# A change to a kernel

A Trainium2 kernel in raw Bass. Each change is traced through the code before it is run; then its result is given, and at the end why.

## The inputs

From the reference program:

~~~python
D_MODEL = 1024
BATCH = 1
SEQ = 512
DEPTH = 2
CHUNK = 64
N_MIXERS = 2
N_A = (DEPTH + 1) // 2
N_B = DEPTH // 2
N_HEADS_A = 16
HEAD_DIM_A = D_MODEL // N_HEADS_A
Q_BLOCK = 128
D_RNN = D_MODEL
N_BLOCKS_B = 8
BLOCK_B = D_RNN // N_BLOCKS_B
CONV_B = 4
LRU_C = 8.0
D_FF = 2816
CONV_F = 3
D_PLE = 256
LN_EPS = 1e-5
ALPHA = (2.0 * DEPTH) ** 0.25
BETA = (8.0 * DEPTH) ** -0.25
kernel_name = "fox_rglru_deepnorm_convffn_hybrid"
~~~

The reference program's inputs, by name, type and shape:

~~~text
x: float32 [1, 512, 1024]
p: float32 [2, 1, 512, 256]
a_w_in: float32 [1, 1024, 3088]
a_b_f: float32 [1, 16]
a_w_out: float32 [1, 1024, 1024]
b_w_in: float32 [1, 1024, 2048]
b_conv_w: float32 [1, 4, 1024]
b_conv_b: float32 [1, 1024]
b_w_a: float32 [1, 8, 128, 128]
b_b_a: float32 [1, 8, 128]
b_w_i: float32 [1, 8, 128, 128]
b_b_i: float32 [1, 8, 128]
b_lam: float32 [1, 1024]
b_w_out: float32 [1, 1024, 1024]
f_w_up: float32 [2, 1024, 5632]
f_conv_w: float32 [2, 3, 5632]
f_conv_b: float32 [2, 5632]
f_w_down: float32 [2, 2816, 1024]
ln1_g: float32 [2, 1024]
ln1_b: float32 [2, 1024]
ln2_g: float32 [2, 1024]
ln2_b: float32 [2, 1024]
ple_w: float32 [2, 256, 1024]
ple_gate_w: float32 [2, 1024, 1024]
ple_gate_b: float32 [2, 1024]
~~~

## The kernel

This version passes the check below. Parts that the changes do not touch are left out, as marked.

~~~python
from contextlib import ExitStack
import concourse.bass as bass
from concourse import mybir
F32 = mybir.dt.float32
F32R = mybir.dt.float32r
BF16 = mybir.dt.bfloat16
ALU = mybir.AluOpType
ACT = mybir.ActivationFunctionType
AX_X = mybir.AxisListType.X
P = 128
SEQ = 512
D_MODEL = 1024
DEPTH = 2
HEADS = 16
HEAD_DIM = D_MODEL // HEADS
D_FF = 2816
D_PLE = 256
CONV_F = 3
CONV_B = 4
LN_EPS = 1e-5
ALPHA = (2.0 * DEPTH) ** 0.25
KT = D_MODEL // P
FT = D_FF // P
PAIRS = HEADS // 2
QT = SEQ // P
UNIT = KT * P
TOGETHER = 5
OUT_TOGETHER = (5, 7)
SHIFT_TILES = 3
SLOTS = 4
TURN_AT = 2
FIRST_AT = (1, 1, 4, 5, 6)
SECOND_AT = (0, 0, 2, 3, 4)
PARTS_AT = 5
PLE_AT = (0, 1, 3)
MASKED = -3.0e38
LOG1P_TERMS = [1.0 / (2 * n + 1) for n in range(9)]
COLS = {}
def _columns():
    at = 0
    for layer in range(DEPTH):
        for name, n in (("ln1_g", KT), ("ln1_b", KT), ("ln2_g", KT), ("ln2_b", KT), ("gate_b", KT),
                        ("conv", 2 * FT * (CONV_F + 1))):
            COLS[name, layer] = at
            at += n
    for name, n in (("rg_conv", KT * (CONV_B + 1)), ("rg_ba", KT), ("rg_bi", KT), ("rg_lam", KT)):
        COLS[name] = at
        at += n
    return at
N_COLS = _columns()
class Phase:
    def __init__(self, slots, iters, widths, first, filled, lead):
        self.slots, self.iters, self.widths, self.first, self.filled, self.lead = (
            slots, iters, widths, first, filled, lead)
    def unit(self, i, r):
        return i * len(self.slots) + (self.first + r)
    def fills(self, i, r):
        s = self.slots[r]
        return i * self.slots.count(s) + (self.filled[s] + self.slots[:r + 1].count(s))
    def slot_free(self, i, r):
        return i * len(self.slots) + (self.first + r + 1 + SLOTS - self.lead[r])
    def done(self, i, r):
        return i * len(self.slots) + (self.first + r + 1 + SLOTS)
def plan():
    whole = [UNIT]
    down = [8 * P, 7 * P, 7 * P]
# ... lines 67 to 75 left out
        before, at = list(filled), first
        for _ in range(iters):
# ... lines 78 to 85 left out
def hybrid_trunk_kernel(nc, xT, pT, w_square, w_down, w_forget, b_forget, w_lru, columns, outT):
    phases = plan()
    with ExitStack() as ctx:
        def sem(name):
            return ctx.enter_context(nc.semaphore(name))
        start = (nc.sbuf_base + 63) // 64 * 64
        size = 207 * 1024
        ctx.enter_context(nc.sbuf_tensor("arena", [P, size // 4], F32))
        at = [start]
        def place(name, shape, dt, where=None):
            n = 4 if dt != BF16 else 2
            for k in shape[1:]:
                n *= k
            n = (n + 63) // 64 * 64
            where = at if where is None else where
            t = nc.alloc_sbuf_tensor_at(name, shape, dt, offset=where[0])
            where[0] += n
            assert where[0] <= start + size, name
            return t
# ... lines 105 to 109 left out
        w_hi = place("w_hi", [P, SLOTS, UNIT], F32R)
        w_lo = place("w_lo", [P, SLOTS, UNIT], F32R)
        cols = place("cols", [P, N_COLS], F32)
        mean_of = place("mean_of", [P, P], F32)
# ... lines 114 to 118 left out
        less_shift = place("less_shift", [P, 1], F32)
# ... lines 120 to 122 left out
        squares = part_total
        shift = place("shift", [P, SEQ], F32)
        dist = place("dist", [P, 2, SEQ], F32)
        total = place("total", [P, SEQ], F32)
# ... lines 127 to 137 left out
        mix_hi = place("mix_hi", [P, KT, SEQ], F32R, a)
# ... lines 139 to 170 left out
        banks = [ctx.enter_context(nc.psum_tensor(f"bank{n}", [P, SEQ], F32)) for n in range(8)]
        c_dram = nc.dram_tensor("forget_rows", (HEADS, SEQ), F32, kind="Internal").ap()
# ... lines 173 to 188 left out
        part_sum, shift_done, shift_ready, parts_ready, sum_ready, mean_done, var_done, var_ready = (
            sem(n) for n in ("part_sum", "shift_done", "shift_ready", "parts_ready", "sum_ready", "mean_done",
                             "var_done", "var_ready"))
# ... lines 192 to 206 left out
        def tail(widths, r):
            return sum(widths[:r % 3])
        def one(t, m):
            return t[:, m, :] if isinstance(m, int) else t[:, bass.ds(m, 1), :].rearrange("p a n -> p (a n)")
        def next_tiles(r):
            return ((), (0,), (1,), (2, 3))[r]
# ... lines 213 to 245 left out
        def _(pool):
# ... lines 247 to 264 left out
            for ph in phases.values():
                with pool.Fori(0, ph.iters) as i:
                    for r, s in enumerate(ph.slots):
# ... lines 268 to 271 left out
                        pool.drain()
                        pool.tensor_scalar(w_hi[:, s, 0:w], stage[:, s, 0:w], 1.0, 0.0, ALU.mult, ALU.add)
                        pool.drain()
                        pool.tensor_tensor(w_lo[:, s, 0:w], stage[:, s, 0:w], w_hi[:, s, 0:w].bitcast(F32),
                                           ALU.subtract).then_inc(unit_split, 1)
        @block.tensor
        def _(pe):
            pe.sem_inc(unit_used, SLOTS)
            def unit_ready(ph, i, r):
                pe.wait_ge(unit_split, ph.done(i, r))
            def three(out, s, c, m_hi, m_lo, first, last):
                pe.matmul(out, w_hi[:, s, c:c + P], m_hi, start=first, stop=False)
                pe.matmul(out, w_hi[:, s, c:c + P], m_lo, start=False, stop=False)
                return pe.matmul(out, w_lo[:, s, c:c + P], m_hi, start=False, stop=last)
            def whole_tile(ph, i, r, bank, hi, lo, beside={}):
                unit_ready(ph, i, r)
                for k in range(KT):
                    if k - 1 in beside:
                        beside[k - 1]()
                    mm = three(banks[bank][:], ph.slots[r], k * P, hi[:, k, :], lo[:, k, :], k == 0, k == KT - 1)
                mm.then_inc(unit_used, 1)
            def norm_shift(n):
                pe.wait_ge(part_sum, n + 1)
                pe.matmul(banks[6][:], shift_of[:], part_total[:], start=True, stop=True).then_inc(shift_done, 1)
            def token_sums(c, src, weights, start, stop):
                for t in range(QT):
                    mm = pe.matmul(banks[6][:, c + t:c + t + 1], src[:, t * P:(t + 1) * P], weights,
                                   start=start and t == 0, stop=stop, skip_group_check=True)
                return mm
            def norm_parts(n):
                pe.wait_ge(parts_ready, n + 1)
                pe.matmul(banks[7][:], mean_of[:], total[:], start=True, stop=False)
                token_sums(0, shift, less_shift[:], True, False)
                token_sums(0, total, mean_of[:, 0:1], False, False)
                token_sums(QT, squares, mean_of[:, 0:1], False, False)
            def norm_mean(n):
                pe.wait_ge(sum_ready, n + 1)
                pe.matmul(banks[7][:], mean_of[:], x[:, KT - 1, :], start=False, stop=True).then_inc(mean_done, 1)
                token_sums(0, x[:, KT - 1, :], mean_of[:, 0:1], False, True)
            def norm_square(n):
                pe.wait_ge(square_done, (n + 1) * KT)
                token_sums(QT, dist[:, (KT - 1) % 2, :], mean_of[:, 0:1], False, True).then_inc(var_done, 1)
            def norm_spread(n):
                for t in range(QT):
                    pe.wait_ge(diag_ready, n * QT + t + 1)
                    mm = pe.matmul(banks[6][:, t * P:(t + 1) * P], mean_of[:], dist[:, 0, t * P:(t + 1) * P],
                                   start=True, stop=True, skip_group_check=True)
                mm.then_inc(spread_done, 1)
            pe.wait_ge(inputs_loaded, 64)
            pe.wait_ge(consts_set, 1)
            for k in range(KT):
                mm = pe.matmul(banks[0][0:HEADS, :], wf[:, k, :], x[:, k, :], start=(k == 0), stop=(k == KT - 1))
            mm.then_inc(fg_done, 1)
            qkv = phases["qkv"]
            S_AT = [(3, 384), (4, 0), (3, 0), (2, 0)]
            def project(j, r, bank, beside={}):
                whole_tile(qkv, j, r, bank, x_hi, x_lo, beside)
            def scores(j, h):
                pe.wait_ge(exp_ready, j * 8 + (h * 4))
                if h == 0:
                    pe.wait_ge(q_read, j + 1)
                    pe.wait_ge(kv_read, j * 2 + 2)
                    pe.wait_ge(row_loaded, j * 16 + 16)
                for t in (3, 2, 0, 1):
                    bank, c = S_AT[t]
                    w = (t + 1) * P
                    pe.matmul(banks[bank][:, c:c + w], q_ext[0:HEAD_DIM + 1, h, t * P:(t + 1) * P],
                              k_ext[0:HEAD_DIM + 1, h, 0:w], start=True, stop=False, skip_group_check=True)
                    mm = pe.matmul(banks[bank][:, c + w - P:c + w], ident_bf[:], mask_bf[:], start=False,
                                   stop=True, skip_group_check=True)
                mm.then_inc(s_done, 1)
            PT_AT = [(5, 0), (6, 0), (5, 0), (5, 256)]
            def turn_probs(j, h, step):
                if step == 0:
                    pe.wait_ge(probs_ready, j * 2 + (h + 1))
                pe.wait_ge(pt_read, j * 6 + (h * 3 + max(step, 1)))
                for kt in ((0,), (1,), (2, 3))[step]:
                    bank, c = PT_AT[kt]
                    for t in range(kt, QT):
                        a0 = (t * (t + 1) // 2 + kt) * P
                        mm = pe.transpose(banks[bank][:, c + (t - kt) * P:c + (t - kt + 1) * P],
                                          probs[:, h, a0:a0 + P], ident[:])
                mm.then_inc(pt_done, 1)
            def sum_values(j, h, tiles):
                if h == 0 and tiles[0] == 0:
                    pe.wait_ge(vt_read, j + 1)
                for kt in tiles:
                    w, c0 = (QT - kt) * P, sum(QT - t for t in range(kt)) * P
                    pe.wait_ge(pt_read, j * 6 + (h * 3 + min(kt, 2) + 2))
                    mm = pe.matmul(banks[7][h * HEAD_DIM:(h + 1) * HEAD_DIM, kt * P:SEQ],
                                   v_tok[:, kt, h * HEAD_DIM:(h + 1) * HEAD_DIM], probs_t[:, c0:c0 + w],
                                   start=(kt == 0), stop=(kt == QT - 1), skip_group_check=True)
                if tiles[-1] == QT - 1:
                    mm.then_inc(pv_done, 1)
            def turn_values(j):
                pe.wait_ge(kv_read, j * 2 + 2)
                pe.wait_ge(o_read, j + 1)
                for t in range(QT):
                    mm = pe.transpose(banks[7][:, t * P:(t + 1) * P], v_chan[:, t * P:(t + 1) * P], ident[:])
                mm.then_inc(vt_done, 1)
            def head(j, h, at):
                steps = (lambda: turn_probs(j, h, 0), lambda: turn_probs(j, h, 1),
                         lambda: turn_probs(j, h, 2), lambda: sum_values(j, h, (0, 1)),
                         lambda: sum_values(j, h, (2, 3)))
                beside = {}
                for k, step in zip(at, steps):
                    beside.setdefault(k, []).append(step)
                return {k: (lambda todo=todo: [step() for step in todo]) for k, todo in beside.items()}
# ... lines 380 to 393 left out
            EARLY_OUT = [(k, r) for r in range(3) for k in range(KT - 1)]
            def early_out(r, beside):
                unit_ready(phases["out0"], 0, r)
                for k, _ in EARLY_OUT[:KT - 1]:
                    if r == 0:
                        pe.wait_ge(mix_lo_ready, k + 1)
                    three(banks[r][:], phases["out0"].slots[r], k * P, mix_hi[:, k, :], mix_lo[:, k, :],
                          k == 0, False)
                    if k in beside:
                        beside[k]()
            scores(PAIRS - 1, 0)
            pe.wait_ge(kv_read, PAIRS * 2)
            early_out(0, {TURN_AT: lambda: turn_values(PAIRS - 1)})
            scores(PAIRS - 1, 1)
            early_out(1, head(PAIRS - 1, 0, FIRST_AT))
            pe.wait_ge(exp_ready, PAIRS * 8)
            early_out(2, head(PAIRS - 1, 1, SECOND_AT))
            def square_phase(name, hi, lo, ready, count, together, between=None, bank_free=None, started=(),
                             beside_last={}):
                ph = phases[name]
                for r in range(4):
                    unit_ready(ph, 0, r)
                    pe.wait_ge(tile_read[name], r + 1)
                steps = [(k, r) for k in range(together) for r in range(4)]
                steps += [(k, r) for r in range(4) for k in range(together, KT)]
                steps = [step for step in steps if step not in started]
                waited = set()
                for k, r in steps:
                    if k == 0 and bank_free is not None:
                        bank_free(r)
                    if k not in waited:
                        waited.add(k)
                        pe.wait_ge(ready, count + k + 1)
                    mm = three(banks[r][:], ph.slots[r], k * P, hi[:, k, :], lo[:, k, :], k == 0, k == KT - 1)
                    if k == KT - 1:
                        mm.then_inc(unit_used, 1)
                if between is not None:
                    between()
                with pe.Fori(1, ph.iters) as i:
                    for r in range(4):
                        pe.wait_ge(tile_read[name], i * 4 + (r + 1))
                        whole_tile(ph, i, r, r, hi, lo, beside_last if r == 3 else {})
            def down_tile(name, layer, i, half, beside=None):
                ph = phases[name]
                pe.wait_ge(tile_read[name], i * 2 + (half + 1))
                k = 0
                for part in range(3):
                    r = half * 3 + part
                    unit_ready(ph, i, r)
                    for c in range(ph.widths[r] // P):
                        if k >= FT - 4:
                            pe.wait_ge(h_lo_ready, layer * FT + 2 + k + 1)
                        mm = three(banks[half][:], ph.slots[r], c * P, h_hi[:, k, :], h_lo[:, k, :],
                                   k == 0, k == FT - 1)
                        k += 1
                    mm.then_inc(unit_used, 1)
                    if part == 1 and beside is not None:
                        beside()
            def down_rounds(name, layer, a, b):
                with pe.Fori(a, b) as i:
                    for half in range(2):
                        down_tile(name, layer, i, half)
            def ple_tiles(name, layer, a, b):
                ph = phases[name]
                for m in range(a, b):
                    r, c = m // 4, m % 4
                    if c == 0:
                        unit_ready(ph, 0, r)
                    pe.wait_ge(p_lo_ready, (layer + 1) * 2)
                    if m >= 4:
                        pe.wait_ge(tile_read[name], m - 3)
                    for k in range(2):
                        mm = three(banks[2 + m % 4][:], ph.slots[r], (c * 2 + k) * P, p_hi[:, k, :], p_lo[:, k, :],
                                   k == 0, k == 1)
                    mm.then_inc(emb_done, 1)
                    if c == 3:
                        pe.wait_ge(emb_done, layer * KT + m + 1)
                        pe.sem_inc(unit_used, 1)
                if b == KT:
                    pe.wait_ge(tile_read[name], KT - 2)
            def rest_of_layer(layer):
                square_phase(f"out{layer}", mix_hi, mix_lo, mix_lo_ready, layer * KT,
                             OUT_TOGETHER[layer], lambda: norm_shift(2 * layer), rg_bank_free if layer else None, () if layer else EARLY_OUT,
                             {PARTS_AT: lambda: norm_parts(2 * layer)})
                norm_mean(2 * layer)
                norm_square(2 * layer)
                norm_spread(2 * layer)
                square_phase(f"up{layer}", x_hi, x_lo, x_lo_ready, (layer * 3 + 1) * KT, TOGETHER)
                pe.wait_ge(tile_read[f"up{layer}"], 4 + 2 * FT - 2)
                down_rounds(f"down{layer}", layer, 0, KT // 4)
                norm_shift(2 * layer + 1)
                down_rounds(f"down{layer}", layer, KT // 4, KT // 2 - 1)
                down_tile(f"down{layer}", layer, KT // 2 - 1, 0)
                down_tile(f"down{layer}", layer, KT // 2 - 1, 1, lambda: norm_parts(2 * layer + 1))
                ple_tiles(f"ple{layer}", layer, 0, PLE_AT[0])
                norm_mean(2 * layer + 1)
                ple_tiles(f"ple{layer}", layer, PLE_AT[0], PLE_AT[1])
                norm_square(2 * layer + 1)
                ple_tiles(f"ple{layer}", layer, PLE_AT[1], PLE_AT[2])
                norm_spread(2 * layer + 1)
                ple_tiles(f"ple{layer}", layer, PLE_AT[2], KT)
                square_phase(f"gate{layer}", x_hi, x_lo, x_lo_ready, (layer * 3 + 2) * KT, TOGETHER)
            def rg_bank_free(r):
                pe.wait_ge((rg_x_read, rg_g_read)[r // 2], KT + 1 + r % 2)
            rest_of_layer(0)
            rg = phases["rg"]
            pe.sem_inc(rg_gates, 2)
            def rg_gate_products(i, half):
                pe.wait_ge(rg_conv, i * 2 + (half + 1))
                pe.wait_ge(lru_w_loaded[half], (i + 1) * 16)
                pe.wait_ge(rg_sig, i * 2 + (half + 1))
                pe.matmul(banks[4 + half * 2][:], w_ai[:, half, 0:P], conv_x[:, half, :], start=True, stop=True)
                pe.matmul(banks[5 + half * 2][:], w_ai[:, half, P:2 * P], conv_x[:, half, :], start=True,
                          stop=True).then_inc(rg_gates, 1)
            def rg_round(i, first):
                for r in range(4):
                    if first:
                        pe.wait_ge(tile_read["gate0"], 4 + KT - 3 + r)
                    if r == 0 and first:
                        pe.wait_ge(x_lo_ready, 3 * KT + 1)
                    pe.wait_ge((rg_x_read, rg_g_read)[r // 2], i * 2 + (r % 2 + 1))
                    whole_tile(rg, i, r, r, next_hi, next_lo,
                               {k: (lambda k=k: pe.wait_ge(x_lo_ready, 3 * KT + k + 2)) for k in range(KT - 1)}
                               if first and r == 0 else {})
                    if r == 2:
                        rg_gate_products(i, 0)
                        rg_gate_products(i, 1)
            rg_round(0, True)
            with pe.Fori(1, rg.iters) as i:
                rg_round(i, False)
            rest_of_layer(1)
        @block.vector
        def _(dve):
            def log1p_twice(q, e, den, q2, acc):
                dve.tensor_scalar(den, e, 2.0, None, ALU.add)
                dve.drain()
                dve.reciprocal(q2, den)
                dve.drain()
                dve.tensor_tensor(q, e, q2, ALU.mult)
                dve.drain()
                dve.tensor_tensor(q2, q, q, ALU.mult)
                dve.drain()
                dve.tensor_scalar(acc, q2, LOG1P_TERMS[-1], None, ALU.mult)
                dve.drain()
                for c in LOG1P_TERMS[-2:0:-1]:
                    dve.scalar_tensor_tensor(acc, acc, c, q2, ALU.add, ALU.mult)
                    dve.drain()
                dve.scalar_tensor_tensor(acc, acc, LOG1P_TERMS[0], q, ALU.add, ALU.mult)
                dve.drain()
            def norm_tile(n, m):
                xm = x[:, m, :]
                dve.tensor_tensor(dist[:, m % 2, :], xm, shift[:], ALU.subtract).then_inc(dist_ready, 1)
            def layer_norm(n, layer, g):
                dve.wait_ge(mean_done, n + 1)
                dve.tensor_tensor(x[:, 0, :], x[:, 0, :], banks[7][:], ALU.subtract)
                dve.wait_ge(var_done, n + 1)
                dve.tensor_copy(norm_stat[:, 0:QT], banks[6][:, 0:QT])
                dve.drain()
                dve.tensor_tensor(norm_stat[:, 0:QT], banks[6][:, 0:QT], norm_stat[:, 0:QT], ALU.mult)
                dve.drain()
                dve.tensor_tensor(norm_stat[:, QT:2 * QT], banks[6][:, QT:2 * QT], norm_stat[:, 0:QT],
                                  ALU.subtract).then_inc(var_ready, 1)
                dve.wait_ge(dev_ready, n + 1)
                dve.reciprocal(norm_stat[:, 0:QT], norm_stat[:, QT:2 * QT])
                dve.drain()
                for t in range(QT):
                    dve.tensor_scalar(dist[:, 0, t * P:(t + 1) * P], ident[:], norm_stat[:, t:t + 1],
                                      float(D_MODEL), ALU.mult, ALU.mult).then_inc(diag_ready, 1)
                dve.wait_ge(spread_done, n + 1)
                for m in range(KT + 1):
                    if m < KT:
                        c = COLS[g, layer] + m
                        dve.scalar_tensor_tensor(x[:, m, :], x[:, m, :], cols[:, c:c + 1], banks[6][:],
                                                 ALU.mult, ALU.mult).then_inc(scaled, 1)
                    if m < KT - 1:
                        dve.tensor_tensor(x[:, m + 1, :], x[:, m + 1, :], banks[7][:], ALU.subtract)
                    if m > 0:
                        dve.wait_ge(x_hi_ready, (x_round[0] * KT) + m)
                        dve.tensor_tensor(x_lo[:, m - 1, :], x[:, m - 1, :], x_hi[:, m - 1, :].bitcast(F32),
                                          ALU.subtract).then_inc(x_lo_ready, 1)
                    dve.drain()
                x_round[0] += 1
            x_round = [0]
            def residual_phase(name, n, per_round, units):
                ph = phases[name]
                def residual(i, r, add_from, add_to):
                    dve.wait_ge(unit_used, ph.done(i, (r + 1) * units - 1))
                    xm = x[:, bass.ds(i * per_round + r, 1), :].rearrange("p a n -> p (a n)") \
                        if not isinstance(i, int) else x[:, i * per_round + r, :]
                    dve.scalar_tensor_tensor(xm, xm, ALPHA, banks[r][:], ALU.mult,
                                             ALU.add).then_inc(tile_read[name], 1)
                    dve.drain()
                    if add_from is not None:
                        dve.tensor_tensor(add_to, add_from, xm, ALU.add)
                def add_square(m, first):
                    dve.wait_ge(square_done, n * KT + m + 1)
                    if first:
                        dve.tensor_copy(squares[:], dist[:, 0, :])
                    else:
                        dve.tensor_tensor(squares[:], squares[:], dist[:, m % 2, :], ALU.add)
                    dve.drain()
# ... lines 595 to 614 left out
            for m in range(KT):
                dve.wait_ge(x_hi_ready, m + 1)
                dve.tensor_tensor(x_lo[:, m, :], x[:, m, :], x_hi[:, m, :].bitcast(F32),
                                  ALU.subtract).then_inc(x_lo_ready, 1)
            x_round[0] = 1
            dve.wait_ge(fg_done, 1)
# ... lines 621 to 632 left out
            def queries(j):
                dve.wait_ge(unit_used, phases["qkv"].done(j, 0))
                dve.wait_ge(s_done, j * 2)
                for h in range(2):
                    dve.tensor_scalar(q_ext[0:HEAD_DIM, h, :], banks[0][h * HEAD_DIM:(h + 1) * HEAD_DIM, :],
                                      HEAD_DIM ** -0.5, None, ALU.mult)
                dve.drain()
                dve.sem_inc(q_read, 1)
            def maxima(j, h):
                dve.wait_ge(s_done, j * 2 + (h + 1))
                for t, (bank, c) in ((3, (2, 0)), (2, (3, 0)), (0, (3, 384)), (1, (4, 0))):
                    mx = dve.tensor_reduce(stat[:, h, t:t + 1], banks[bank][:, c:c + (t + 1) * P], AX_X, ALU.max,
                                           negate=True)
                    mx.then_inc(max_ready, 1)
            def normalise(j, h):
                dve.wait_ge(exp_ready, j * 8 + (h * 4 + 4))
                dve.reciprocal(stat[:, h, 8:12], stat[:, h, 4:8])
                dve.drain()
                for t in range(QT):
                    a0, w = t * (t + 1) // 2 * P, (t + 1) * P
                    nm = dve.tensor_scalar(probs[:, h, a0:a0 + w], probs[:, h, a0:a0 + w],
                                           stat[:, h, 8 + t:9 + t], None, ALU.mult)
                dve.drain()
                dve.sem_inc(probs_ready, 1)
            def mixed(j):
                dve.wait_ge(mix_hi_ready, j + 1)
                lo = mix_lo[:, bass.ds(j, 1), :].rearrange("p a n -> p (a n)")
                hi = mix_hi[:, bass.ds(j, 1), :].rearrange("p a n -> p (a n)")
                dve.tensor_tensor(lo, banks[7][:], hi.bitcast(F32), ALU.subtract)
                dve.drain()
                dve.sem_inc(mix_lo_ready, 1)
                dve.sem_inc(o_read, 1)
# ... lines 665 to 684 left out
            def conv_ffn(layer):
                name = f"up{layer}"
                base = COLS["conv", layer]
                with dve.Fori(0, FT // 2) as i:
                    for half in range(2):
                        for part in (1, 0):
                            r = half * 2 + part
                            c = (i * 4 + r) * (CONV_F + 1) + base
                            t = tmp[:, r, :]
                            dve.wait_ge(conv_first, layer * 2 * FT + i * 4 + (half * 2 + (2 - part)))
                            dve.scalar_tensor_tensor(t[:, 1:SEQ], banks[r][:, 0:SEQ - 1], cols[:, bass.ds(c + 1, 1)],
                                                     t[:, 1:SEQ], ALU.mult, ALU.add)
                            dve.drain()
                            dve.scalar_tensor_tensor(t[:, 2:SEQ], banks[r][:, 0:SEQ - 2], cols[:, bass.ds(c, 1)],
                                                     t[:, 2:SEQ], ALU.mult, ALU.add).then_inc(conv_done, 1)
                            dve.wait_ge(conv_done, layer * 2 * FT + i * 4 + (half * 2 + (2 - part)))
                        dve.sem_inc(tile_read[name], 2)
                        n = layer * FT + i * 2 + (half + 1)
                        dve.wait_ge(gelu_done, n)
                        dve.tensor_tensor(tmp[:, half * 2, :], tmp[:, half * 2, :], tmp[:, half * 2 + 1, :],
                                          ALU.mult).then_inc(h_ready, 1)
                        dve.wait_ge(h_hi_ready, n)
                        lo = h_lo[:, bass.ds(i * 2 + half, 1), :].rearrange("p a n -> p (a n)")
                        hi = h_hi[:, bass.ds(i * 2 + half, 1), :].rearrange("p a n -> p (a n)")
                        dve.tensor_tensor(lo, tmp[:, half * 2, :], hi.bitcast(F32), ALU.subtract)\
                            .then_inc(h_lo_ready, 1)
            def embed(layer):
                for k in range(2):
                    dve.wait_ge(p_hi_ready, layer * 2 + k + 1)
                    dve.tensor_tensor(p_lo[:, k, :], p_in[:, k, :], p_hi[:, k, :].bitcast(F32),
                                      ALU.subtract).then_inc(p_lo_ready, 1)
            def gate(layer):
                last = layer == DEPTH - 1
                with dve.Fori(0, 2) as i:
                    for r in range(4):
                        m = i * 4 + r
                        xm = x[:, bass.ds(m, 1), :].rearrange("p a n -> p (a n)")
                        dve.wait_ge(gated, i * 4 + (layer * KT + r + 1))
                        dve.tensor_tensor(tmp[:, r, :], tmp[:, r, :],
                                          emb[:, bass.ds(m, 1), :].rearrange("p a n -> p (a n)"), ALU.mult)
                        dve.drain()
                        dve.tensor_tensor(xm, xm, tmp[:, r, :], ALU.add).then_inc(emb_added, 1)
                        dve.drain()
                        if not last:
                            for m in next_tiles(r):
                                dve.wait_ge(x_hi_ready, i * 4 + (x_round[0] * KT + m + 1))
                                dve.tensor_tensor(one(next_lo, i * 4 + m), one(x, i * 4 + m),
                                                  one(next_hi, i * 4 + m).bitcast(F32),
                                                  ALU.subtract).then_inc(x_lo_ready, 1)
                x_round[0] += not last
            def rest_of_layer(layer):
                residual_phase(f"out{layer}", 2 * layer, 4, 1)
                dve.sem_inc(tile_read[f"up{layer}"], 4)
                layer_norm(2 * layer, layer, "ln1_g")
                dve.sem_inc(tile_read[f"down{layer}"], 2)
                conv_ffn(layer)
                embed(layer)
                residual_phase(f"down{layer}", 2 * layer + 1, 2, 3)
                layer_norm(2 * layer + 1, layer, "ln2_g")
                gate(layer)
# ... lines 745 to 755 left out
            dve.drain()
            dve.tensor_scalar(lz, lam4[:, 5, :], -2.0, None, ALU.mult).then_inc(lam_abs, 1)
            dve.sem_inc(h_lo_ready, 2)
            dve.sem_inc(emb_added, 4)
# ... lines 760 to 763 left out
            def rg_convolve(i, half):
                c = (i * 2 + half) * (CONV_B + 1) + COLS["rg_conv"]
                dve.wait_ge(rg_first, i * 2 + (half + 1))
                for lag in range(1, CONV_B):
                    dve.scalar_tensor_tensor(conv_x[:, half, lag:SEQ], banks[half][:, 0:SEQ - lag],
                                             cols[:, bass.ds(c + (CONV_B - 1 - lag), 1)],
                                             conv_x[:, half, lag:SEQ], ALU.mult, ALU.add)
                    dve.drain()
                dve.sem_inc(rg_x_read, 1)
                dve.sem_inc(rg_conv, 1)
            def rg_input(i, half):
                dve.wait_ge(rg_sig, i * 2 + (half + 3))
                dve.tensor_tensor(gate_i[:, half, :], gate_i[:, half, :], conv_x[:, half, :], ALU.mult)
            def rg_scan(i, half):
                dve.wait_ge(rg_sqrt, i * 2 + (half + 1))
                dve.scalar_tensor_tensor(drive[:], decay[:, half, :], 1.0, half_t[:, half, :], ALU.add, ALU.mult)
                dve.drain()
                dve.tensor_tensor(drive[:], drive[:], gate_i[:, half, :], ALU.mult)
                dve.drain()
                dve.tensor_tensor_scan(state[:, half, :], decay[:, half, :], drive[:], 0.0, ALU.mult, ALU.add)
                dve.drain()
            def rg_output(i, half):
                dve.wait_ge(rg_gelu, i * 2 + (half + 1))
                dve.tensor_tensor(state[:, half, :], state[:, half, :], gelu_g[:, half, :],
                                  ALU.mult).then_inc(rg_y, 1)
            def rg_low(i, half):
                dve.wait_ge(mix_hi_ready, i * 2 + (half + 1 + KT))
                m = i * 2 + half
                dve.tensor_tensor(one(mix_lo, m), state[:, half, :], one(mix_hi, m).bitcast(F32),
                                  ALU.subtract).then_inc(mix_lo_ready, 1)
            with dve.Fori(0, KT // 2) as i:
                for step in (rg_convolve, rg_input, rg_scan, rg_output, rg_low):
# ... lines 796 to 799 left out
        def _(act):
            x_round = [0]
            def norm_squares(n):
                act.wait_ge(shift_done, n + 1)
                act.copy(shift[:], banks[6][:]).then_inc(shift_ready, 1)
                for m in range(KT):
                    act.wait_ge(dist_ready, n * KT + m + 1)
                    act.activation(dist[:, m % 2, :], dist[:, m % 2, :], ACT.Square).then_inc(square_done, 1)
            def layer_norm(n, layer, b, beside=None):
                act.wait_ge(var_ready, n + 1)
                act.activation(norm_stat[:, QT:2 * QT], norm_stat[:, QT:2 * QT], ACT.Sqrt,
                               bias=LN_EPS).then_inc(dev_ready, 1)
                for m in range(KT):
                    c = COLS[b, layer] + m
                    act.wait_ge(scaled, n * KT + m + 1)
                    act.activation(x_hi[:, m, :], x[:, m, :], ACT.Identity, bias=cols[:, c:c + 1])
                    act.activation(x[:, m, :], x[:, m, :], ACT.Identity,
                                   bias=cols[:, c:c + 1]).then_inc(x_hi_ready, 1)
                    if beside is not None and m < KT // 2:
                        beside(m)
# ... lines 820 to 827 left out
            def keys(j, scored):
                act.wait_ge(unit_used, phases["qkv"].done(j, 1))
                if scored:
                    act.wait_ge(s_done, j * 2)
                act.dma_start(k_ext[HEAD_DIM:HEAD_DIM + 1, :, :],
                              c_dram.rearrange("(j h) n -> j h n", h=2)[bass.ds(j, 1), :, :]).then_inc(row_loaded, 16)
                for h in range(2):
                    act.copy(k_ext[0:HEAD_DIM, h, :], banks[1][h * HEAD_DIM:(h + 1) * HEAD_DIM, :])
                act.drain()
                act.sem_inc(kv_read, 1)
            def values(j, turned):
                act.wait_ge(unit_used, phases["qkv"].done(j, 2))
                if turned:
                    act.wait_ge(vt_done, j)
                act.copy(v_chan[:], banks[0][:]).then_inc(kv_read, 1)
            def token_values(j):
                act.wait_ge(vt_done, j + 1)
                act.copy(v_tok[:].rearrange("p t c -> p (t c)"), banks[7][:]).then_inc(vt_read, 1)
            def exponentials(j, h, weighed):
                if weighed:
                    act.wait_ge(pt_done, j * 6 - (3 - h * 3))
                for n, (t, (bank, c)) in enumerate(((3, (2, 0)), (2, (3, 0)), (0, (3, 384)), (1, (4, 0)))):
                    act.wait_ge(max_ready, j * 8 + (h * 4 + max(n + 1, 3 if n in (1, 2) else 0)))
                    a0, w = t * (t + 1) // 2 * P, (t + 1) * P
                    act.activation(probs[:, h, a0:a0 + w], banks[bank][:, c:c + w], ACT.Exp,
                                   bias=stat[:, h, t:t + 1], accum_out=stat[:, h, 4 + t:5 + t])
                    act.drain()
                    act.sem_inc(exp_ready, 1)
            def turned_probs(j, h, weighed):
                for step, (bank, a0, w) in enumerate(((5, 0, 512), (6, 512, 384), (5, 896, 384))):
                    act.wait_ge(pt_done, j * 6 + (h * 3 + step + 1))
                    if step == 0 and weighed:
                        act.wait_ge(pv_done, j * 2 + h)
                    act.copy(probs_t[:, a0:a0 + w], banks[bank][:, 0:w]).then_inc(pt_read, 1)
            def outputs(j):
                act.wait_ge(pv_done, j * 2 + 2)
                act.copy(mix_hi[:, bass.ds(j, 1), :].rearrange("p a n -> p (a n)"), banks[7][:])\
                    .then_inc(mix_hi_ready, 1)
            def attend(j, j_next, project_it, first):
                exponentials(j, 0, not first)
                token_values(j)
                exponentials(j, 1, not first)
                turned_probs(j, 0, not first)
                if project_it:
                    keys(j_next, True)
                turned_probs(j, 1, True)
                outputs(j)
                if project_it:
                    values(j_next, True)
# ... lines 877 to 883 left out
            def conv_ffn(layer):
                name = f"up{layer}"
                base = COLS["conv", layer]
                with act.Fori(0, FT // 2) as i:
                    for half in range(2):
                        act.wait_ge(unit_used, phases[name].done(i, half * 2 + 1))
                        act.wait_ge(h_lo_ready, i * 2 + (layer * FT + half + 1))
                        for part in (1, 0):
                            r = half * 2 + part
                            c = (i * 4 + r) * (CONV_F + 1) + base
                            act.activation(tmp[:, r, :], banks[r][:], ACT.Identity, bias=cols[:, bass.ds(c + 3, 1)],
                                           scale=cols[:, bass.ds(c + 2, 1)]).then_inc(conv_first, 1)
                        act.wait_ge(conv_done, i * 4 + (layer * 2 * FT + half * 2 + 1))
                        act.activation(tmp[:, half * 2 + 1, :], tmp[:, half * 2 + 1, :],
                                       ACT.Gelu_apprx_tanh).then_inc(gelu_done, 1)
                        act.wait_ge(h_ready, i * 2 + (layer * FT + half + 1))
                        act.copy(h_hi[:, bass.ds(i * 2 + half, 1), :].rearrange("p a n -> p (a n)"),
                                 tmp[:, half * 2, :]).then_inc(h_hi_ready, 1)
            def embedding_input(layer):
                act.wait_ge(unit_used, phases[f"up{layer}"].done(2 * FT // 4 - 1, 3))
                act.wait_ge(h_lo_ready, layer * FT + 2 + FT)
                act.dma_start(p_in[:], pT[layer]).then_inc(p_loaded, 16)
                act.wait_ge(p_loaded, 16 * (layer + 1))
                for k in range(2):
                    act.copy(p_hi[:, k, :], p_in[:, k, :]).then_inc(p_hi_ready, 1)
            def embedding(layer, a, b):
                for m in range(a, b):
                    act.wait_ge(emb_done, layer * KT + m + 1)
                    act.copy(emb[:, m, :], banks[2 + m % 4][:]).then_inc(tile_read[f"ple{layer}"], 1)
            def gate(layer):
                name = f"gate{layer}"
                with act.Fori(0, 2) as i:
                    for r in range(4):
                        act.wait_ge(unit_used, phases[name].done(i, r))
                        act.wait_ge(emb_added, i * 4 + (layer * KT + r + 1))
                        act.activation(tmp[:, r, :], banks[r][:], ACT.Sigmoid,
                                       bias=cols[:, bass.ds(i * 4 + (COLS["gate_b", layer] + r), 1)])\
                            .then_inc(gated, 1)
                        act.drain()
                        act.sem_inc(tile_read[name], 1)
                        if layer < DEPTH - 1:
                            for m in next_tiles(r):
                                act.wait_ge(emb_added, i * 4 + (4 + layer * KT + m + 1))
                                act.copy(one(next_hi, i * 4 + m), one(x, i * 4 + m)).then_inc(x_hi_ready, 1)
            def rest_of_layer(layer):
                norm_squares(2 * layer)
                layer_norm(2 * layer, layer, "ln1_b")
                conv_ffn(layer)
                embedding_input(layer)
                norm_squares(2 * layer + 1)
                embedding(layer, 0, PLE_AT[2])
                act.sem_inc(tile_read[f"gate{layer}"], 4)
                layer_norm(2 * layer + 1, layer, "ln2_b",
                           lambda m: embedding(layer, KT // 2 + m if m else PLE_AT[2], KT // 2 + m + 1))
                gate(layer)
            act.wait_ge(lam_abs, 1)
            act.activation(lam4[:, 1, :], lam4[:, 1, :], ACT.Exp, scale=-1.0).then_inc(lam_exp, 1)
            rest_of_layer(0)
            act.wait_ge(lam_abs, 2)
            act.sem_inc(rg_sig, 2)
            act.sem_inc(rg_g_read, 2)
            rg = phases["rg"]
            def col(c):
                return cols[:, c:c + 1] if isinstance(c, int) else cols[:, bass.ds(c, 1)]
            def rg_blocks(i, reused):
                if reused:
                    act.wait_ge(rg_y, i * 2)
                for half in range(2):
                    c = (i * 2 + half) * (CONV_B + 1) + COLS["rg_conv"]
# ... lines 953 to 964 left out
                for half in range(2):
                    at = bass.ds(i * 2 + half, 1) if not isinstance(i, int) else slice(half, half + 1)
                    act.activation(decay[:, half, :], gate_r[:, half, :], ACT.Exp, scale=lam4[:, 0, at])
                    act.activation(half_t[:, half, :], gate_r[:, half, :], ACT.Tanh, scale=lam4[:, 5, at])
# ... lines 969 to 976 left out
                for half in range(2):
                    act.wait_ge(rg_y, i * 2 + (half + 1))
                    act.copy(one(mix_hi, i * 2 + half), state[:, half, :]).then_inc(mix_hi_ready, 1)
            rg_blocks(0, False)
            with act.Fori(1, rg.iters) as i:
                rg_blocks(i, True)
            rest_of_layer(1)
def _tiles(w):
    k, n = w.shape[0] // P, w.shape[1] // P
    return w.reshape(k, P, n, P).transpose(2, 1, 0, 3).reshape(n, P, k * P)
def _per_channel(v):
    return v.reshape(-1, P).T
def kernel(**inputs):
# ... lines 990 to 996 left out
    def rest(layer):
        up = _tiles(g["f_w_up"][layer])
        out = [up[half * FT + j] for j in range(FT) for half in range(2)]
        ple = _tiles(g["ple_w"][layer])
        out += [np.concatenate([ple[4 * n + c] for c in range(4)], axis=1) for n in range(2)]
        return out + list(_tiles(g["ple_gate_w"][layer]))
# ... lines 1003 to 1007 left out
    for layer in range(DEPTH):
# ... lines 1009 to 1029 left out
    ins = [nc.dram_tensor(n, a.shape, F32, kind="ExternalInput").ap() for n, a in arrays.items()]
    out = nc.dram_tensor("outT", (KT, P, SEQ), F32, kind="ExternalOutput").ap()
# ... lines 1032 to 1035 left out
~~~

## The check

Each version is built for the chip and then run in the instruction-level simulator with its race detector on. The run must end, and the outputs must be finite and agree with the reference within bounds. A version can fail by a data race, a semaphore race, a deadlock, NaN or inf, wrong values, a read of memory that it has not written, or a refusal by the build. The simulator fills memory that was never written with NaN and refuses most reads of bytes that still belong to an earlier tile.

## Change 1, to the kernel above

~~~diff
--- before.py
+++ after.py
@@ -31,8 +31,9 @@
 TURN_AT = 2
 FIRST_AT = (1, 1, 4, 5, 6)
 SECOND_AT = (0, 0, 2, 3, 4)
-PARTS_AT = 5
-PLE_AT = (0, 1, 3)
+PARTS_AT = 4
+PLE_AT = (1, 3)
+WARM = (2, 4, 6)
 MASKED = -3.0e38
 LOG1P_TERMS = [1.0 / (2 * n + 1) for n in range(9)]
 COLS = {}
@@ -298,25 +299,31 @@
                     mm = pe.matmul(banks[6][:, c + t:c + t + 1], src[:, t * P:(t + 1) * P], weights,
                                    start=start and t == 0, stop=stop, skip_group_check=True)
                 return mm
-            def norm_parts(n):
-                pe.wait_ge(parts_ready, n + 1)
-                pe.matmul(banks[7][:], mean_of[:], total[:], start=True, stop=False)
-                token_sums(0, shift, less_shift[:], True, False)
-                token_sums(0, total, mean_of[:, 0:1], False, False)
-                token_sums(QT, squares, mean_of[:, 0:1], False, False)
-            def norm_mean(n):
+            def norm_parts(n, step):
+                if step == 0:
+                    pe.wait_ge(parts_ready, n + 1)
+                    pe.matmul(banks[7][:], mean_of[:], total[:], start=True, stop=False)
+                    token_sums(0, shift, less_shift[:], True, False)
+                if step == 1:
+                    token_sums(0, total, mean_of[:, 0:1], False, False)
+                if step == 2:
+                    token_sums(QT, squares, mean_of[:, 0:1], False, False)
+            def norm_sums(n):
                 pe.wait_ge(sum_ready, n + 1)
-                pe.matmul(banks[7][:], mean_of[:], x[:, KT - 1, :], start=False, stop=True).then_inc(mean_done, 1)
                 token_sums(0, x[:, KT - 1, :], mean_of[:, 0:1], False, True)
-            def norm_square(n):
+                keep_warm(WARM[0])
                 pe.wait_ge(square_done, (n + 1) * KT)
                 token_sums(QT, dist[:, (KT - 1) % 2, :], mean_of[:, 0:1], False, True).then_inc(var_done, 1)
+                pe.matmul(banks[7][:], mean_of[:], x[:, KT - 1, :], start=False, stop=True).then_inc(mean_done, 1)
             def norm_spread(n):
                 for t in range(QT):
                     pe.wait_ge(diag_ready, n * QT + t + 1)
                     mm = pe.matmul(banks[6][:, t * P:(t + 1) * P], mean_of[:], dist[:, 0, t * P:(t + 1) * P],
                                    start=True, stop=True, skip_group_check=True)
                 mm.then_inc(spread_done, 1)
+            def keep_warm(count):
+                for _ in range(count):
+                    pe.matmul(banks[5][:], w_hi[:, 0, 0:P], mix_hi[:, 0, :], start=True, stop=True)
             pe.wait_ge(inputs_loaded, 64)
             pe.wait_ge(consts_set, 1)
             for k in range(KT):
@@ -433,7 +440,7 @@
                     for r in range(4):
                         pe.wait_ge(tile_read[name], i * 4 + (r + 1))
                         whole_tile(ph, i, r, r, hi, lo, beside_last if r == 3 else {})
-            def down_tile(name, layer, i, half, beside=None):
+            def down_tile(name, layer, i, half, beside={}):
                 ph = phases[name]
                 pe.wait_ge(tile_read[name], i * 2 + (half + 1))
                 k = 0
@@ -443,12 +450,12 @@
                     for c in range(ph.widths[r] // P):
                         if k >= FT - 4:
                             pe.wait_ge(h_lo_ready, layer * FT + 2 + k + 1)
+                        if k - 1 in beside:
+                            beside[k - 1]()
                         mm = three(banks[half][:], ph.slots[r], c * P, h_hi[:, k, :], h_lo[:, k, :],
                                    k == 0, k == FT - 1)
                         k += 1
                     mm.then_inc(unit_used, 1)
-                    if part == 1 and beside is not None:
-                        beside()
             def down_rounds(name, layer, a, b):
                 with pe.Fori(a, b) as i:
                     for half in range(2):
@@ -474,24 +481,24 @@
             def rest_of_layer(layer):
                 square_phase(f"out{layer}", mix_hi, mix_lo, mix_lo_ready, layer * KT,
                              OUT_TOGETHER[layer], lambda: norm_shift(2 * layer), rg_bank_free if layer else None, () if layer else EARLY_OUT,
-                             {PARTS_AT: lambda: norm_parts(2 * layer)})
-                norm_mean(2 * layer)
-                norm_square(2 * layer)
+                             {PARTS_AT + step: (lambda step=step: norm_parts(2 * layer, step)) for step in range(3)})
+                norm_sums(2 * layer)
+                keep_warm(WARM[1])
                 norm_spread(2 * layer)
+                keep_warm(WARM[2])
                 square_phase(f"up{layer}", x_hi, x_lo, x_lo_ready, (layer * 3 + 1) * KT, TOGETHER)
                 pe.wait_ge(tile_read[f"up{layer}"], 4 + 2 * FT - 2)
                 down_rounds(f"down{layer}", layer, 0, KT // 4)
                 norm_shift(2 * layer + 1)
                 down_rounds(f"down{layer}", layer, KT // 4, KT // 2 - 1)
                 down_tile(f"down{layer}", layer, KT // 2 - 1, 0)
-                down_tile(f"down{layer}", layer, KT // 2 - 1, 1, lambda: norm_parts(2 * layer + 1))
+                down_tile(f"down{layer}", layer, KT // 2 - 1, 1,
+                          {2 * KT - 4 + 2 * step: (lambda step=step: norm_parts(2 * layer + 1, step)) for step in range(3)})
                 ple_tiles(f"ple{layer}", layer, 0, PLE_AT[0])
-                norm_mean(2 * layer + 1)
+                norm_sums(2 * layer + 1)
                 ple_tiles(f"ple{layer}", layer, PLE_AT[0], PLE_AT[1])
-                norm_square(2 * layer + 1)
-                ple_tiles(f"ple{layer}", layer, PLE_AT[1], PLE_AT[2])
                 norm_spread(2 * layer + 1)
-                ple_tiles(f"ple{layer}", layer, PLE_AT[2], KT)
+                ple_tiles(f"ple{layer}", layer, PLE_AT[1], KT)
                 square_phase(f"gate{layer}", x_hi, x_lo, x_lo_ready, (layer * 3 + 2) * KT, TOGETHER)
             def rg_bank_free(r):
                 pe.wait_ge((rg_x_read, rg_g_read)[r // 2], KT + 1 + r % 2)
@@ -544,8 +551,6 @@
                 xm = x[:, m, :]
                 dve.tensor_tensor(dist[:, m % 2, :], xm, shift[:], ALU.subtract).then_inc(dist_ready, 1)
             def layer_norm(n, layer, g):
-                dve.wait_ge(mean_done, n + 1)
-                dve.tensor_tensor(x[:, 0, :], x[:, 0, :], banks[7][:], ALU.subtract)
                 dve.wait_ge(var_done, n + 1)
                 dve.tensor_copy(norm_stat[:, 0:QT], banks[6][:, 0:QT])
                 dve.drain()
@@ -559,6 +564,8 @@
                 for t in range(QT):
                     dve.tensor_scalar(dist[:, 0, t * P:(t + 1) * P], ident[:], norm_stat[:, t:t + 1],
                                       float(D_MODEL), ALU.mult, ALU.mult).then_inc(diag_ready, 1)
+                dve.wait_ge(mean_done, n + 1)
+                dve.tensor_tensor(x[:, 0, :], x[:, 0, :], banks[7][:], ALU.subtract)
                 dve.wait_ge(spread_done, n + 1)
                 for m in range(KT + 1):
                     if m < KT:
@@ -931,10 +938,10 @@
                 conv_ffn(layer)
                 embedding_input(layer)
                 norm_squares(2 * layer + 1)
-                embedding(layer, 0, PLE_AT[2])
+                embedding(layer, 0, PLE_AT[1])
                 act.sem_inc(tile_read[f"gate{layer}"], 4)
                 layer_norm(2 * layer + 1, layer, "ln2_b",
-                           lambda m: embedding(layer, KT // 2 + m if m else PLE_AT[2], KT // 2 + m + 1))
+                           lambda m: embedding(layer, KT // 2 + m if m else PLE_AT[1], KT // 2 + m + 1))
                 gate(layer)
             act.wait_ge(lam_abs, 1)
             act.activation(lam4[:, 1, :], lam4[:, 1, :], ACT.Exp, scale=-1.0).then_inc(lam_exp, 1)
~~~

### Trace

1. The diff, in order.
 - Constants: `PARTS_AT` 5 to 4, `PLE_AT` becomes `(1, 3)`, new `WARM = (2, 4, 6)`.
 - `norm_parts(n, step)`: split in three; banks 6 and 7, `total`, `shift`, `squares`.
 - `norm_sums`: replaces `norm_mean` and `norm_square`; the bank 7 matmul with `mean_done` moves behind `var_done`, and `keep_warm(WARM[0])` sits between.
 - `keep_warm`: writes bank 5, reads `w_hi[:, 0, 0:P]` and `mix_hi[:, 0, :]`; no wait, no increment.
 - `down_tile`: `beside` becomes a dict keyed by `k`.
 - `rest_of_layer` (PE): new calls, keep-warm after `norm_sums` and after `norm_spread`.
 - DVE `layer_norm`: the `mean_done` wait and the `x[:, 0, :]` subtract move behind the diagonals.
 - ACT: `PLE_AT[2]` becomes `PLE_AT[1]`.

2. `PLE_AT`. PE's embedding tiles are now m = 0, then `norm_sums`, then 1 and 2, then `norm_spread`, then 3 to 7. ACT does `embedding(layer, 0, 3)`, then m = 3 beside tile 0, then 5, 6, 7 for `KT // 2 + m` with m = 1..3, where m = 0 covers 3 and 4. Old `PLE_AT[2]` was 3 and new `PLE_AT[1]` is 3, so ACT's order is unchanged. Tile m = 3 is still issued after `norm_spread`. The counts agree.

3. Split parts. In the out phase the keys are 4, 5, 6, and `whole_tile` tests `k - 1 in beside` for k up to 7, so all three run before k = 5, 6, 7. In `down_tile` the keys are 12, 14, 16, tested with k up to 21; all run. Can `parts_ready` deadlock there? Its producer is in lines left out of `residual_phase`. The earlier call came after part 1 of half 1, which is 15 columns into the tile; the first step now comes before k = 13, inside that same tile. The last unit increment PE gives before either point that closes a whole tile is that of half 0, and DVE's `residual` waits on whole tiles (`ph.done(i, (r + 1) * units - 1)`). In the out phase likewise the tile is r = 3 in both versions. DVE therefore sees the same finished tiles, and moving within the tile adds no cycle.

4. Accumulation flags. Bank 6 gets `start` only from `shift` at t = 0, which clears the bits of the bank; the later columns overwrite first and then add. PSUM's rule in the Trainium skill is that bits are cleared per bank and quadrant by `first_mm`. Bank 5's `start=True` clears only bank 5, and the down tile's matmuls go to bank 0 or 1. Bank 7 starts with `total` and ends with `x[:, KT - 1, :]`. The sums are intact.

5. The moved `mean_done`. PE: `x[:, 7, :]` sums, warm, `square_done` wait, the `var_done` matmul, then the bank 7 matmul with `mean_done`. DVE: waits `var_done`, reads bank 6, writes diagonals, waits `mean_done`, then subtracts from bank 7. PE's mean matmul waits on nothing from DVE after `var_done`, so no cycle. Does DVE alter `x[:, 7, :]` before PE reads it? Its first change is in the `m` loop after `mean_done`. The `x[:, 0, :]` subtract now precedes `spread_done` and `scalar_tensor_tensor(x[:, 0, :]...)` without a drain, with only a sequencer wait between. The Trainium skill warns that a same-engine read after write on VectorE is not safe by queue order alone. Previously several drains lay between. PE's spread normally finishes after the last `diag_ready`, but `spread_done` comes from PE and does not order DVE's own subtract against its next read. This is a suspicion: a new unordered write and read of `x[:, 0, :]` on one engine. Whether the check tests it depends on how same-engine hazards are modelled; set aside as possible. It may be noted that `x[:, m + 1, :]` in the loop does have `dve.drain()` before its next use, which suggests that drains are needed here.

6. `keep_warm` output, bank 5. Layer 0: bank 5 last held turned probabilities, read by ACT's `turned_probs`; `sum_values` with kt = 2, 3 waits `pt_read` at `j * 6 + h * 3 + 4`, and that is before PE finishes the out phase. Layer 1: bank 5 held gate products; their readers are in left-out lines of `rg_blocks`, but `out1` waits for `mix_lo_ready` at every k, and that increment descends from the scan which uses the gates. Embedding: keep-warm runs after m = 0, and m = 3 is the first tile into `banks[2 + 3 % 4]`, bank 5. Nobody reads bank 5 in between. Back-to-back writes are on one engine. Bank 5 closes.

7. `keep_warm` operand `mix_hi[:, 0, :]`. It is placed at `a`, so it may share bytes with other buffers; lines 139 to 170 are left out. At the out-phase norm it was written by ACT and its values were waited for through `mix_lo_ready`. At the down-phase norm its bytes may belong to another name; the printed lines do not settle that.

8. `keep_warm` operand `w_hi[:, 0, 0:P]`. Who writes it? Pool: `pool.tensor_scalar(w_hi[:, s, 0:w], stage[:, s, 0:w], 1.0, 0.0, ...)` for each unit, slot after slot. PE tells Pool that a slot may be overwritten only through `unit_used`, and PE learns that a slot is filled only through `unit_split`, waited in `unit_ready`. Is slot 0 in use around the norm? `square_phase` calls `unit_ready(ph, 0, r)` for r = 0..3 before any product, and `steps` interleaves four units, so four distinct slots are live; with `SLOTS = 4`, slot 0 belongs to both `out0` and `up0`.

9. Counting it for `out0`, iteration 1 (the last of 2). PE finishes the round's unit in slot 0 and does `mm.then_inc(unit_used, 1)`. By `slot_free`, whose lead counts back from the new unit, the refill of slot 0 for `up0` needs that earlier use only. PE's last wait on `unit_split` in `out0` is `done(1, 3)`, the unit r = 3 of that round. Pool's loop runs phases in order, so the `up0` split of slot 0 comes after that count and PE has not waited for it.

10. Next on PE: `norm_sums(0)` waits `sum_ready` (DVE), then `keep_warm(2)` reads `w_hi[:, 0, 0:P]`. `unit_ready` for `up0` comes only inside `square_phase("up0")`, after `keep_warm(4)` and `keep_warm(6)`. Could another wait cover it? `sum_ready`, `square_done` and `diag_ready` come from the norm chain of DVE and ACT, whose printed waits are on `unit_used`, PE's norm semaphores and each other, not on `unit_split`. Could Pool be held back until after keep-warm? Keep-warm carries no increment, and slot 0's `unit_used` was already given. So Pool's write of slot 0 and PE's twelve reads of the same 128 columns have no order either way. The chip's engines are independent and order only through semaphores. The values do not matter, since bank 5 is thrown away, but the access is a race on the first norm of layer 0.

11. Down norm: after ple m = 0, PE has waited for ple's first unit only; the gate units, which again use all four slots, raise the same question for slot 0. The finding does not need it.

12. Weighing. The build has nothing to refuse: keep-warm's operands are both F32R in SBUF, its output 512 fp32 in one bank. No wait closes a cycle, and the numbers of the norm are as before. The certain fault is the unguarded read of `w_hi` slot 0 against Pool's refill, met first in the layer 0 norm; the `x[:, 0, :]` pair without a drain is a second, later one of the same class. The forecast is a data race.

Verdict before the run: it fails with a data race (chance of passing: 6 in 100).

### Result

The version failed with a data race.

~~~text
RaceCondition: Single-core race (core 0)
READ(w_hi_53) without proper synchronization with prior op WRITE(w_hi_53) which is Pool instruction #122, but this READ is only synchronized with Pool instructions through #120.
Prior Instruction I-777 :  PL TensorScalarPtr out=[dt.float32r@w_hi_53_set:[[4096, 128], [1, 1024]]] in=[dt.float32@stage_52_set:[[4096, 128], [1, 1024]], 1, 0] op0=AluOpType.mult reverse0=False op1=AluOpType.add reverse1=False apply_transpose=False is_tensor_scalar_addr=False is_scalar_tensor_tensor=False is_tensor_tensor_scan=False negate_second_output=False 
Current Instruction I-1913 :  PE Matmult out=[dt.float32@bank5_set:[[512, 128], [1, 512]]] in=[dt.float32r@mix_hi_75_set:[[4096, 128], [1, 512]], dt.float32r@w_hi_53_set:[[4096, 128], [1, 128]]] start_tensor_calc=True stop_tensor_calc=True tile_size=(128, 128) tile_position=(0, 0) 
~~~

## Trying a fix

Step 10 found it: I-1913 is `keep_warm` writing bank5, and its `w_hi` read is synchronized through Pool #120, not Pool's write #122 (I-777). The repair reads `mean_of` and `shift` instead, which also removes step 7's `mix_hi` doubt, and drains step 5's `x[:, 0, :]` subtract.

~~~diff
--- before.py
+++ after.py
@@ -324,5 +324,5 @@
             def keep_warm(count):
                 for _ in range(count):
-                    pe.matmul(banks[5][:], w_hi[:, 0, 0:P], mix_hi[:, 0, :], start=True, stop=True)
+                    pe.matmul(banks[5][:], mean_of[:], shift[:], start=True, stop=True)
             pe.wait_ge(inputs_loaded, 64)
             pe.wait_ge(consts_set, 1)
@@ -567,4 +567,5 @@
                 dve.wait_ge(mean_done, n + 1)
                 dve.tensor_tensor(x[:, 0, :], x[:, 0, :], banks[7][:], ALU.subtract)
+                dve.drain()
                 dve.wait_ge(spread_done, n + 1)
                 for m in range(KT + 1):
~~~

`mean_of` is constant after `consts_set`. `shift` was already ordered for PE by `parts_ready`, and ACT rewrites it only after the next `shift_done`, which PE gives after the warming products. The drain separates the subtract from its reader. No count or allocation changes. The remaining risks are a left-out reader of bank 5 and another hidden ordering fault in the moved norm steps; both look small. Chance of passing: 88 in 100.

The patched version passed the check.

The run confirms that the check accepts the patched version, which was not run on a chip. The patch cures the fault: all warming products stay, twelve in each out-phase norm and two in each down-phase norm, none reads a buffer that Pool refills, and only the F32R operands are given up. The drain was not run alone. That `parts_ready` orders `shift` for PE, and that `mean_of` stays constant, rest on left-out lines; `token_sums` already read `shift` after that wait.

## Why change 1 failed

The deciding rule comes from the code: PE learns that a slot is filled by `pe.wait_ge(unit_split, ph.done(i, r))` in `unit_ready`, and Pool learns that it is free by `unit_used`. Before the change, the printed products that read `w_hi` all stood between those two. The likely place of the report is layer 0's first norm; the message does not name the call.

On a chip the reported pair should do no damage: the read cannot alter `w_hi`, and bank 5 is next written for use by `ple_tiles` with `k == 0` as start, which overwrites, as the PSUM skill page states. Only the checker objects to it.

The trace in hindsight. Steps 8 to 10 decided it: slot 0 is read with no `unit_split` wait, in twelve reads (2 + 4 + 6) before `up0`'s `unit_ready`. Step 4 is false in "Bank 6 gets `start` only from `shift`": `norm_shift` and `norm_spread` also write bank 6 with `start=True`, outside the open sums. The slot order, the refill count and layer 1's gate readers (steps 6, 8, 9, 11) rested on left-out lines. Step 5's second fault, the undrained subtract of `x[:, 0, :]`, is absent from the patched version, which adds `dve.drain()`; no run settles whether the checker would report it, though the VectorE skill page says such a read can be stale. Step 7's doubt about `mix_hi` in the down norm was never settled, and it no longer matters, since the warming products read `shift` instead.

To carry over. When filler matmuls are added, check that each operand's read is ordered after its buffer's fill and before its refill, for example by the filled and free semaphores of a real use, or take operands that nothing rewrites in that stretch. A discarded result does not order the read against the engine that refills the slot.
